# Two mixer blocks (retention, Fourier, RWKV, mLSTM) and an expert lookup

A Trainium2 kernel in Tile, and a series of changes to it. Each change is traced through the code, then its result is given.

The kernel carries 256 tokens of width 1024 through `block1`, `block2` and an expert stage, with the matrix products shown in fp32 or in high and low F32R parts such as `split` and `scaling` make. TensorE matmuls and transposes write PSUM tiles of `[P, 512]` F32, one bank each, from tags "b" and "d" with four slots each; ScalarE and VectorE copy or combine them into SBUF. `_Slots` hands out SBUF buffers by size class (2048, 4096 and 8192 bytes per partition) and takes them back in `free`. In `block1` a loop over eight heads forms retention scores, and in `rwkv` a loop over two 128-token blocks inverts triangular matrices held as two 64-token diagonal blocks, level by level, with `turn` transposing between levels. All waits between engines, and all slot handovers, are generated from the tiles that each instruction reads and writes.

## The inputs

The reference program's inputs, by name, type and shape:

~~~text
x: float32 [1, 256, 1024]
c: float32 [1, 1024]
ctx: float32 [1, 256, 1024]
c_ctx: float32 [1024]
w_mod: float32 [1, 1024, 6144]
b_mod: float32 [1, 6144]
norm1_w: float32 [1, 1024]
w_in: float32 [1, 1024, 3584]
ret_decay_f: float32 [1, 8]
ret_decay_b: float32 [1, 8]
w_ret_out: float32 [1, 1024, 1024]
w_four_out: float32 [1, 512, 1024]
w_branch_gate: float32 [1, 1024, 2048]
b_branch_gate: float32 [1, 2048]
w_out: float32 [1, 1024, 1024]
norm2_w: float32 [1, 1024]
w_up: float32 [1, 1024, 5632]
conv_w: float32 [1, 3, 5632]
conv_b: float32 [1, 5632]
w_down: float32 [1, 2816, 1024]
final_norm_w: float32 [1024]
norm1_g_2: float32 [1, 1024]
w_in_2: float32 [1, 1024, 5896]
rw_mu_2: float32 [1, 1792]
rw_w0_2: float32 [1, 512]
rw_w_up_2: float32 [1, 64, 512]
rw_a0_2: float32 [1, 512]
rw_a_up_2: float32 [1, 64, 512]
rw_g_up_2: float32 [1, 128, 512]
rw_k_k_2: float32 [1, 512]
rw_k_a_2: float32 [1, 512]
rw_r_k_2: float32 [1, 8, 64]
rw_gn_w_2: float32 [1, 512]
rw_gn_b_2: float32 [1, 512]
ml_conv_q_w_2: float32 [1, 4, 512]
ml_conv_q_b_2: float32 [1, 512]
ml_conv_k_w_2: float32 [1, 4, 512]
ml_conv_k_b_2: float32 [1, 512]
ml_b_i_2: float32 [1, 4]
ml_b_f_2: float32 [1, 4]
ml_norm_w_2: float32 [1, 512]
gate_b_2: float32 [1, 2048]
p_rw_2: float32 [1, 512, 1024]
p_ml_2: float32 [1, 512, 1024]
w_out_2: float32 [1, 1024, 1024]
norm2_g_2: float32 [1, 1024]
peer_w_q_2: float32 [1, 1024, 2048]
peer_sub_keys_2: float32 [1, 8, 2, 128, 128]
peer_u_2: float32 [1, 16384, 1024]
peer_v_2: float32 [1, 16384, 1024]
final_g_2: float32 [1024]
~~~

## The kernel

This version passes the check below. Parts that the changes do not touch are left out, as marked.

~~~python
import math
from contextlib import ExitStack
import numpy as np
import concourse.bass as bass
import concourse.tile as tile
from concourse import mybir
from concourse._compat import with_exitstack
F32 = mybir.dt.float32
F32R = mybir.dt.float32r
BF16 = mybir.dt.bfloat16
U32 = mybir.dt.uint32
AF = mybir.ActivationFunctionType
ALU = mybir.AluOpType
AX = mybir.AxisListType
PSUM = bass.MemoryType.PSUM
P = 128
T = 256
D = 1024
KT = D // P
NB = T // P
RH = 8
FFN = 2816
NUP = 11
TOPK = 16
PH = 8
START = "ssssmqmmmnnnnqffhssssxqlfcqfqf"
GATES = 8
HEADS = (27, 28, 30, 32)
RING = 8
BESIDE = (("v", 1), ("o", 1), ("q", 1), ("k", 1), ("g0", 2), ("g1", 2), ("g2", 1), ("g3", 1))
EPS = 1e-6
def _blob(parts):
    cols, off, arrs = {}, 0, []
    for name, a in parts:
        a = np.asarray(a, np.float32)
        full = np.zeros((P, int(np.prod(a.shape[1:]))), np.float32)
        full[: a.shape[0]] = a.reshape(a.shape[0], -1)
        cols[name] = (off, a.shape)
        off += full.shape[1]
        arrs.append(full)
    return np.ascontiguousarray(np.concatenate(arrs, axis=1)), cols
def _consts1():
    p = np.arange(P)
# ... lines 44 to 46 left out
    col = (t % 64).astype(np.float32)
    ang = np.concatenate([row[:, None] * inv, col[:, None] * inv], axis=-1).astype(np.float32)
    cos = np.cos(ang).astype(np.float32).T[p % 32]
    sin = np.sin(ang).astype(np.float32).T[p % 32]
    rot = np.zeros((P, P), np.float32)
    for m in range(P):
        if m % 64 < 32:
            rot[m + 32, m] = -1.0
        else:
            rot[m - 32, m] = 1.0
    al = 2 * np.pi * np.outer(t, t) / T
    dl = np.concatenate([np.cos(al)[:, :129], np.sin(al)[:, 1:128]], axis=1) / 16.0
    ad = 2 * np.pi * np.outer(p, p) / P
    dd = np.concatenate([np.cos(ad), -np.sin(ad), np.sin(ad)], axis=1) / math.sqrt(P)
    global _DFT
    _DFT = np.ascontiguousarray(np.concatenate([dl[:P], dl[P:], dd], axis=1).astype(np.float32))
    c = np.arange(384)[None, :] - 128 - p[:, None]
    return [
        ("rot", rot), ("cos", cos), ("sin", sin),
        ("toepa", np.maximum(c, 0)), ("toepb", np.maximum(-c, 0)),
        ("ip1", np.tile(t + 1, (P, 1))), ("rev", np.tile(T - t, (P, 1))),
    ]
def _consts2():
    p = np.arange(P)
    t = np.arange(T)
    same = (p[:, None] // 64) == (p[None, :] // 64)
    strict = same & (p[:, None] < p[None, :])
    incl = same & (p[:, None] <= p[None, :])
    lev = []
    for s in (1, 2, 4, 8, 16, 32):
        i, j = p[:, None], p[None, :]
        lev.append((i // (2 * s) == j // (2 * s)) & (i % (2 * s) >= s) & (j % (2 * s) < s))
    hs = np.zeros((P, 4, 8))
    for tl in range(4):
        hs[p, tl, 2 * tl + p // 64] = 1
    hst = np.zeros((8, 4, P))
    for tl in range(4):
        hst[2 * tl + p // 64, tl, p] = 1
    sel4 = np.zeros((4, 4, P))
    for h in range(4):
        sel4[h, h, :] = 1
    fsel = np.zeros((8, 4))
    for h in range(4):
        fsel[4 + h, h] = 1
    return [
        ("bones", same),
        ("rwmask", np.stack([strict, incl], axis=1)),
        ("lev", np.stack(lev[1:], axis=1)),
        ("lev1t", lev[0].T),
        ("hs", hs), ("hst", hst), ("sel4", sel4), ("fsel", fsel),
        ("reset", np.tile((t % 64 != 0), (P, 1))),
        ("causal", p[:, None] <= p[None, :]),
    ]
def _cols(v):
    return np.asarray(v).reshape(-1, P).T
def _vec1(i):
    lk = np.arange(P)[:, None] + P * np.arange(2)[None, :]
    parts = [
        ("bmod", _cols(i["b_mod"][0])), ("n1w", _cols(i["norm1_w"][0])), ("n2w", _cols(i["norm2_w"][0])),
        ("fnw", _cols(i["final_norm_w"])), ("bbg", _cols(i["b_branch_gate"][0])),
        ("cw", np.stack([_cols(i["conv_w"][0, j]) for j in range(3)], axis=1)),
        ("cb", _cols(i["conv_b"][0])),
        ("dfp", _cols(np.repeat(i["ret_decay_f"][0], 64))), ("dbp", _cols(np.repeat(i["ret_decay_b"][0], 64))),
        ("dfr", np.broadcast_to(i["ret_decay_f"][0], (P, 8))), ("dbr", np.broadcast_to(i["ret_decay_b"][0], (P, 8))),
        ("cv", np.stack([_cols(i["c"][0]), _cols(i["c_ctx"])], axis=2)),
        ("wl", np.stack([255 - lk, lk], axis=1)),
    ]
    return parts
def _vec2(i):
    g = lambda n: i[n + "_2"][0]
    parts = [
        ("n1g", _cols(g("norm1_g"))), ("mu", _cols(g("rw_mu"))), ("w0", _cols(g("rw_w0"))),
        ("a0", _cols(g("rw_a0"))), ("kk", _cols(g("rw_k_k"))), ("ka", _cols(g("rw_k_a"))),
        ("rk", _cols(g("rw_r_k").reshape(-1))), ("gnw", _cols(g("rw_gn_w"))), ("gnb", _cols(g("rw_gn_b"))),
        ("cqw", np.stack([_cols(g("ml_conv_q_w")[j]) for j in range(4)], axis=1)), ("cqb", _cols(g("ml_conv_q_b"))),
        ("ckw", np.stack([_cols(g("ml_conv_k_w")[j]) for j in range(4)], axis=1)), ("ckb", _cols(g("ml_conv_k_b"))),
        ("mnw", _cols(g("ml_norm_w"))), ("gb", _cols(g("gate_b"))), ("n2g", _cols(g("norm2_g"))),
        ("bi", g("ml_b_i").reshape(4, 1)), ("bf", g("ml_b_f").reshape(4, 1)),
    ]
    return parts
def _chunks(w, width=512):
    k, n = w.shape
    return np.ascontiguousarray(w.reshape(k // P, P, n // width, width).transpose(2, 1, 0, 3))
def _layout(i):
# ... lines 131 to 134 left out
    io = np.ascontiguousarray(np.stack([np.eye(P), np.ones((P, P)), np.ones((P, P)), np.tile(np.arange(P), (P, 1))], axis=1).astype(np.float32))
    ft = lambda x: np.ascontiguousarray(x.T.reshape(KT, P, T).transpose(1, 0, 2))
    wup = i["w_up"][0]
    wup = np.concatenate([np.concatenate([wup[:, j * 256:(j + 1) * 256], wup[:, FFN + j * 256:FFN + (j + 1) * 256]], axis=1)
                          for j in range(NUP)], axis=1)
    w2 = i["w_in_2"][0]
    a = {
        "xt": ft(i["x"][0]), "ct": ft(i["ctx"][0]),
        "vec1": v1, "con1": k1, "cv2": v2, "io": io, "dft": _DFT,
        "lora": np.ascontiguousarray(np.concatenate(
            [np.concatenate([i["rw_w_up_2"][0], i["rw_a_up_2"][0]], axis=0), i["rw_g_up_2"][0]], axis=1)),
        "wmod": _chunks(i["w_mod"][0]), "win": _chunks(i["w_in"][0]),
        "wro": _chunks(i["w_ret_out"][0]), "wfo": _chunks(i["w_four_out"][0]),
# ... lines 148 to 160 left out
def pulls(work, n):
    def f():
        for _ in range(n):
            next(work, None)
    return f
class _Slots:
    def __init__(self, classes):
        self.classes = sorted(classes)
        self.pool = {c: pool for c, _, pool in classes}
        self.free_ = {c: [f"s{c}_{i}" for i in range(n)] for c, n, _ in classes}
        self.at = {}
    def __call__(self, shape, name, dt=F32):
        n = int(np.prod(shape[1:])) * 4
        c = next(c for c, *_ in self.classes if c >= n)
        tag = self.free_[c].pop(0)
        t = self.pool[c].tile(shape, dt, tag=tag, name=name)
        self.at[name] = (c, tag)
        return t
    def free(self, *names):
        for n in names:
            c, tag = self.at.pop(n)
            self.free_[c].append(tag)
class _Builder:
    def __init__(self, tc, a, v1c, v2c, out, dbg):
        self.tc, self.nc, self.a, self.out, self.dbg = tc, tc.nc, a, out, dbg
        self.v1c, self.v2c = v1c, v2c
        self.busy = False
        self.ahead = []
    def dump(self, name, ap):
        if self.dbg is not None and name in self.dbg:
            self.nc.sync.dma_start(self.dbg[name], ap)
    def ps(self, name, dt=F32):
        return self.pp.tile([P, 512], dt, tag="b", name=name, bufs=4)
    def psd(self, name):
        return self.pp.tile([P, 512], F32, tag="d", name=name, bufs=4)
    def tmp(self, shape, name, dt=F32):
        n = int(np.prod(shape[1:]))
        tag, bufs = next(x[1:] for x in ((64, "t0", 8), (256, "t1", 6), (512, "t2", 4)) if x[0] >= n)
        return self.tp.tile(shape, dt, tag=tag, name=name, bufs=bufs)
    def split(self, src, h, l):
        self.nc.scalar.copy(h, src)
        self.nc.vector.tensor_sub(l, src, h.bitcast(F32))
    def weights(self, src, n=512, kts=2, raw=None):
# ... lines 204 to 206 left out
        wf = v(self.wp.tile([P, 1024], F32, tag="wf", name="wf", bufs=4) if raw is None else raw)
        wh = v(self.wp.tile([P, 1024], F32R, tag="wh", name="wh", bufs=3))
        wl = v(self.wp.tile([P, 1024], F32R, tag="wl", name="wl", bufs=3))
# ... lines 210 to 213 left out
    def mm_b(self, ps, w, xs, k0, kts, c0, start, stop, n=P):
        nc, (xh, xl), (wh, wl) = self.nc, xs, w
        for k in range(kts):
            s, e = start and k == 0, stop and k == kts - 1
            p, q = wh[:, k, c0:c0 + n], wl[:, k, c0:c0 + n]
            nc.tensor.matmul(ps, p, xh[:, k0 + k, :], start=s, stop=False, skip_group_check=True)
            nc.tensor.matmul(ps, p, xl[:, k0 + k, :], start=False, stop=False, skip_group_check=True)
            nc.tensor.matmul(ps, q, xh[:, k0 + k, :], start=False, stop=e, skip_group_check=True)
    def mm_a(self, ps, w, xs, k0, kts, b, n, start, stop):
        nc, (xh, xl), (wh, wl) = self.nc, xs, w
        for k in range(kts):
            s, e = start and k == 0, stop and k == kts - 1
            x, y = xh[:, k0 + k, b * P:(b + 1) * P], xl[:, k0 + k, b * P:(b + 1) * P]
            nc.tensor.matmul(ps, x, wh[:, k, :n], start=s, stop=False)
            nc.tensor.matmul(ps, x, wl[:, k, :n], start=False, stop=False)
            nc.tensor.matmul(ps, y, wh[:, k, :n], start=False, stop=e)
    def lin(self, src, kts, n, bs=(), as_=(), beside=None):
        for _ in self.lin_units(src, kts, n, bs, as_, beside):
            pass
# ... lines 233 to 307 left out
    def scaling(self, xt, mul, h, l):
        nc = self.nc
        for k in range(KT):
            nc.scalar.activation(h[:, k], xt[:, k], AF.Copy, scale=mul[:, k:k + 1])
            nc.vector.scalar_tensor_tensor(l[:, k], xt[:, k], mul[:, k:k + 1], h[:, k].bitcast(F32), op0=ALU.mult, op1=ALU.subtract)
            yield
    def normed(self, xt, r, mul, add):
        h, l = (self.hp.tile([P, KT, T], F32R, tag=i, name="hx" + i) for i in "hl")
        return (h, l), self.norming(xt, r, mul, add, h, l)
    def blob(self, src, cols, name, tag, width, queue=None):
        t = self.cp.tile([P, width], F32, tag=tag, name=name)
        (queue or self.nc.sync).dma_start(t[:, :src.shape[1]], src)
        def get(n):
            o, shp = cols[n]
            w = int(np.prod(shp[1:]))
            ap = t[:shp[0], o:o + w]
            if len(shp) == 3:
                ap = ap.rearrange("p (a b) -> p a b", a=shp[1])
            return ap
# ... lines 327 to 341 left out
    def block1(self, xt):
        nc, tc, a, S = self.nc, self.tc, self.a, self.S
        V = self.V1
# ... lines 345 to 347 left out
        cs = cp.tile([P, KT, 2], F32, name="cs")
        nc.scalar.activation(cs, V("cv"), AF.Silu)
        mod = cp.tile([P, 48], F32, name="mod")
        modc = cp.tile([P, 16], F32, name="modc")
        def mod_load(j, k0):
            wf = self.wp.tile([P, 1024], F32, tag="wf", name="wf", bufs=4).rearrange("p (k n) -> p k n", k=2)
            nc.sync.dma_start(wf, a["wmod"][j][:, k0:k0 + 2])
            return wf
        cs2 = cp.tile([P, KT, 4], F32R, name="cs2")
# ... lines 357 to 402 left out
        m1 = cp.tile([P, 2, KT], F32, name="m1")
        def scales(j):
            js = slice(4 * j, 4 * j + 4)
            for i, m in enumerate((mod, modc)):
                nc.vector.scalar_tensor_tensor(m1[:, i, js], m[:, 8 + 4 * j:12 + 4 * j], 1.0, V("n1w")[:, js], op0=ALU.add, op1=ALU.mult)
# ... lines 408 to 410 left out
        lgp = cp.tile([P, 2, 4], F32, name="lgp")
        lgr = cp.tile([P, 2, 8], F32, name="lgr")
# ... lines 413 to 418 left out
        wctx = cp.tile([P, 2, 2, 8], F32, name="wctx")
# ... lines 420 to 423 left out
        f2 = cp.tile([P, KT], F32, name="f2")
# ... lines 425 to 439 left out
        def fcopy(ps, b):
            nc.scalar.copy(f[:, b], ps)
# ... lines 442 to 445 left out
        for i in START:
# ... lines 447 to 454 left out
            elif i == "l":
                self.C1 = C = self.blob(a["con1"], self.v1c[1], "con1", "blob", self.wid)
            else:
                next(work[i], None)
        late = self.norming(xct, rc, m1[:, 1], modc[:, 0:8], *hc)
        kt = S([P, 4, T], "kt")
        kw = S([P, 2, 2, 512], "kw")
        def kctx(ps, b):
            ps = ps.rearrange("p (h d) -> p h d", h=8)
            for i in range(2):
                nc.vector.tensor_mul(kw[:, i, b].rearrange("p (h d) -> p h d", h=8), ps,
                                     wctx[:, i, b, :, None].to_broadcast([P, 8, 64]))
        units = iter(range(1000))
        def beside():
            n = next(units)
            if n < 12 or n % 2 == 0:
                next(rest, None)
        self.lin(a["win"][1], KT, 512, bs=[(hx, self.rope(kt, 1.0))], as_=[(hc, kctx)], beside=pulls(late, 2))
        S.free("xct")
        v = S([P, 2, D], "v")
        vc = S([P, 2, D], "vc")
        for j in range(2):
            def copy_to(dst, j=j):
                def f(ps, b):
                    nc.scalar.copy(dst[:, b, j * 512:(j + 1) * 512], ps)
                return f
            self.lin(a["win"][2 + j], KT, 512, as_=[(hc, copy_to(vc)), (hx, copy_to(v))], beside=beside)
        S.free("hch", "hcl")
        st = S([P, 2, RH, P], "st")
        nc.gpsimd.memset(st[64:, :, ::2], 0.0)
        nc.gpsimd.memset(st[:64, :, 1::2], 0.0)
        for i in range(2):
            r = slice(64 * i, 64 * i + 64)
            nc.gpsimd.tensor_copy(qz[i][r], qt[r])
        for i in range(2):
            ps = self.ps("psst").rearrange("p (a e) -> p a e", a=4)
            for h in range(RH):
                for b in range(2):
                    nc.tensor.matmul(ps[64 * (h % 2):64 * (h % 2) + 64, h // 2, :], kw[:, i, b, h * 64:(h + 1) * 64],
                                     vc[:, b, h * P:(h + 1) * P], start=b == 0, stop=b == 1)
            for b in range(2):
                r = slice(64 * b, 64 * b + 64)
                nc.scalar.copy(st[r, i, b::2], ps[r])
        next(rest)
        S.free("kw", "vc")
        self.dump("qt", qt)
        self.dump("kt", kt)
        self.dump("st", st)
        stat = cp.tile([P, 2, RH, 2], F32, name="stat")
        o = S([P, 2, D], "o")
        for h in range(RH):
            if h % 2 == 0:
                qd = self.tmp([P, 2, T], "qd")
                for i, n in enumerate(("ip1", "rev")):
                    nc.scalar.activation(qd[:, i], C(n), AF.Exp, scale=lgp[:, i, h // 2:h // 2 + 1])
                    nc.vector.tensor_mul(qd[:, i], qd[:, i], qt[:, h // 2])
            e = self.tmp([P, 384], "toe")
            nc.vector.tensor_scalar(e, C("toepb"), lgr[:, 1, h:h + 1], None, op0=ALU.mult)
            nc.vector.scalar_tensor_tensor(e, C("toepa"), lgr[:, 0, h:h + 1], e, op0=ALU.mult, op1=ALU.add)
            nc.scalar.activation(e, e, AF.Exp)
            nc.vector.tensor_add(e[:, 128:256], e[:, 128:256], ident)
            ps = self.ps("pssc").rearrange("p (a t) -> p a t", a=2)
            pt = self.tmp([P, 2, T], "pt")
            for j in range(2):
                nc.tensor.matmul(ps[:, j], kt[:, h // 2, j * P:(j + 1) * P], qz[h % 2][:, h // 2, :], start=True, stop=True)
                nc.vector.tensor_mul(pt[:, j], ps[:, j], e[:, 128:384] if j == 0 else e[:, 0:256])
            po = self.ps("pso")
            for b in range(2):
                q = po[:, b * P:(b + 1) * P]
                for j in range(2):
                    nc.tensor.matmul(q, pt[:, j, b * P:(b + 1) * P], v[:, j, h * P:(h + 1) * P], start=j == 0, stop=False)
                for i in range(2):
                    nc.tensor.matmul(q, qd[:, i, b * P:(b + 1) * P], st[:, i, h], start=False, stop=i == 1)
            for b in range(2):
                bs = self.tmp([P, 6], "bs")
                nc.vector.bn_stats(bs, po[:, b * P:(b + 1) * P])
                nc.vector.bn_aggr(stat[:, b, h], bs)
            nc.scalar.copy(o[:, :, h * P:(h + 1) * P], po[:, :256].rearrange("p (b e) -> p b e", b=2))
        self.dump("o", o)
        S.free("v", "kt", "qt", "st", "qz0", "qz1")
        gs = S([P, 2, D], "gs")
        for j in range(2):
            def silu(ps, b, j=j):
                nc.scalar.activation(gs[:, b, j * 512:(j + 1) * 512], ps, AF.Silu)
# ... lines 539 to 541 left out
        for j in range(4):
            def gates(ps, n0, j=j):
                for i in range(2):
                    n = 4 * j + n0 + i
                    nc.scalar.activation((gr if n < 8 else gf)[:, n % 8], ps[:, i], AF.Sigmoid, bias=V("bbg")[:, n:n + 1])
            self.lin(a["wbg"][j], KT, 512, bs=[(hx, gates)], beside=beside)
        foh = S([P, 4, T], "foh", F32R)
        fol = S([P, 4, T], "fol", F32R)
        dl = self.tmp([P, 2, T], "dl")
        nc.gpsimd.dma_start(dl, a["dft"][:, :512].rearrange("p (b t) -> p b t", b=2))
        dd = self.tmp([P, 3, P], "dd")
        nc.gpsimd.dma_start(dd, a["dft"][:, 512:].rearrange("p (a e) -> p a e", a=3))
        for g in range(4):
            ps = self.ps("psf")
            for b in range(2):
                nc.tensor.matmul(ps[:, :T], f[:, b, g * P:(g + 1) * P], dl[:, b], start=b == 0, stop=b == 1)
            s = self.tmp([P, 2, T], "fs")
            nc.scalar.copy(s[:, 0], ps[:, :T])
            nc.vector.tensor_copy(s[:, 1, :127], ps[:, 127:0:-1])
            nc.vector.tensor_copy(s[:, 1, 127:254], ps[:, 255:128:-1])
            pz = self.ps("psz")
            for i, (w, x) in enumerate(((0, s[:, 0, :129]), (0, s[:, 1, :127]), (1, s[:, 0, 129:]), (2, s[:, 1, 127:254]))):
                o0, o1 = ((0, 129), (129, 256), (1, 128), (129, 256))[i]
                nc.tensor.matmul(pz[:, o0:o1], dd[:, w], x, start=i == 0, stop=i > 1, skip_group_check=True)
            self.split(pz[:, :T], foh[:, g], fol[:, g])
        S.free("f")
        rs = cp.tile([P, 2, RH], F32, name="rs8")
        nc.scalar.activation(rs, stat[:, :, :, 1], AF.Sqrt, bias=self.eps)
# ... lines 570 to 576 left out
        roh, rol = (self.hp.tile([P, KT, T], F32R, tag=i, name="ro" + i) for i in "hl")
# ... lines 578 to 586 left out
        sums = self.squares(xt, last=3, warm=True)
        def half():
            yield beside()
            yield beside()
            for _ in range(2):
                for _ in range(2):
                    next(sums)
                yield beside()
        half = pulls(half(), 1)
        for j in range(2):
            def yout(ps, n0, j=j):
                for i in range(2):
                    n = 4 * j + n0 + i
                    nc.vector.scalar_tensor_tensor(xt[:, n], ps[:, i], mod[:, 16 + n:17 + n], xt[:, n], op0=ALU.mult, op1=ALU.add)
# ... lines 601 to 605 left out
        m2 = cp.tile([P, KT], F32, name="m2")
# ... lines 607 to 611 left out
        def down(j, fh, fl):
            for k in range(2):
                w = self.weights(a["wdn"][j][:, k:k + 1], D, 1)
                for n in range(8):
                    self.mm_b(acc[n // 2][:, n % 2], w, (fh[:, k:k + 1], fl[:, k:k + 1]), 0, 1, n * P,
                              j == 0 and k == 0 and n % 2 == 0, j == NUP - 1 and k == 1)
            S.free("fh%d" % j, "fl%d" % j)
# ... lines 619 to 625 left out
            def conv(ps, n0, j=j):
                cv = self.tmp([P, 2, T], "cv")
                for i in range(2):
                    n = (0 if n0 == 0 else 22) + 2 * j + i
                    nc.scalar.activation(cv[:, i], ps[:, i], AF.Identity, bias=cb[:, n:n + 1], scale=cw[:, 1, n:n + 1])
                    nc.vector.scalar_tensor_tensor(cv[:, i, 1:], ps[:, i, :T - 1], cw[:, 0, n:n + 1], cv[:, i, 1:], op0=ALU.mult, op1=ALU.add)
                    nc.vector.scalar_tensor_tensor(cv[:, i, :T - 1], ps[:, i, 1:], cw[:, 2, n:n + 1], cv[:, i, :T - 1], op0=ALU.mult, op1=ALU.add)
                act[n0] = cv
# ... lines 634 to 651 left out
            def first(ps, n0, j=j):
                n = 4 * j + n0
                nc.vector.tensor_mul(gf[:, n:n + 2], ps, gf[:, n:n + 2])
# ... lines 655 to 659 left out
            def second(ps, n0, j=j):
                n = 4 * j + n0
                nc.vector.tensor_mul(gr[:, n:n + 2], ps, gr[:, n:n + 2])
                nc.vector.tensor_add(gr[:, n:n + 2], gr[:, n:n + 2], gf[:, n:n + 2])
                self.split(gr[:, n:n + 2], mh[:, n:n + 2], ml[:, n:n + 2])
            self.lin(one[0][j], one[1], 512, bs=[(x, second)], beside=beside)
        return mh, ml
    def block2(self, xt, C, V):
        nc, tc, a, S = self.nc, self.tc, self.a, self.S
        gp, f = self.cp, self.V1("fnw")
        fn = gp.tile([P, KT], F32, name="fn")
# ... lines 671 to 676 left out
        def early():
            for n in ("mq", "mk", "og"):
                pre[n] = S([P, 4, T], n)
            for n in ("gr", "gf"):
                pre[n] = S([P, KT, T], n)
# ... lines 682 to 684 left out
        va = self.va = self.cp.tile([P, 2, 4, P + 1], F32, name="va")
        nc.vector.memset(va[:, :, :, P:], 1.0)
        gr, gf = pre["gr"], pre["gf"]
        def vcopy(ps, b):
            nc.scalar.copy(va[:, b, :, :P], ps.rearrange("p (h d) -> p h d", h=4))
        def osig(ps, n0):
            nc.scalar.activation(pre["og"][:, n0:n0 + 2], ps, AF.Sigmoid)
        def gates(j):
            def f(ps, n0):
                for i in range(2):
                    n = 4 * j + n0 + i
                    nc.scalar.activation((gr if n < 8 else gf)[:, n % 8], ps[:, i], AF.Sigmoid, bias=V("gb")[:, n:n + 1])
            return f
# ... lines 698 to 710 left out
        def last():
            for _ in chain:
                pass
            return self.ym
# ... lines 715 to 722 left out
        th, tl = (self.hp.tile([P, KT, T], F32R, tag=i, name="hx" + i) for i in "hl")
# ... lines 724 to 726 left out
            def yout(ps, n0, j=j):
                n = 4 * j + n0
                nc.vector.tensor_add(xt[:, n:n + 2], ps, xt[:, n:n + 2])
# ... lines 730 to 746 left out
    def rwkv(self, hx, soon, xt, r, C, V):
        nc, tc, a, S = self.nc, self.tc, self.a, self.S
        ident, rp = self.ident, self.cp
        omu = rp.tile([P, 14], F32, name="omu")
        nc.vector.tensor_scalar(omu, V("mu"), -1.0, 1.0, op0=ALU.mult, op1=ALU.add)
        def shift(dst, m0, by=None):
            def consume(ps, n0):
                if by is not None:
                    u = self.tmp([P, 2, T], "zu")
                    nc.vector.tensor_mul(u, ps, by[:, None, :].to_broadcast([P, 2, T]))
                    ps = u
                for i in range(2):
                    d, m = dst[:, n0 + i], m0 + n0 + i
                    nc.scalar.activation(d, ps[:, i], AF.Copy, scale=omu[:, m:m + 1])
                    nc.vector.scalar_tensor_tensor(d[:, 1:], ps[:, i, :T - 1], V("mu")[:, m:m + 1], d[:, 1:], op0=ALU.mult, op1=ALU.add)
# ... lines 762 to 799 left out
        bz = [S([P, 4, 4, 64], "bz%d" % b) for b in range(2)]
        bon, vs = at, lw
        oka = rp.tile([P, 4], F32, name="oka")
        nc.vector.tensor_scalar(oka, V("ka"), -1.0, 1.0, op0=ALU.mult, op1=ALU.add)
        pend = rp.tile([P, 4, 4], F32, name="pend")
        sp = lambda x: x.rearrange("p (b t) -> p b t", b=2)
        half = lambda x: x.rearrange("p (c t) -> p c t", c=2)
        for n in range(4):
            c = math.exp(-0.5)
            cl = self.tmp([P, T], "cl")
            nc.vector.tensor_tensor_scan(cl, C("reset"), lw[:, n], 0.0, op0=ALU.mult, op1=ALU.add)
            pm = self.tmp([P, T], "pm")
            nc.vector.tensor_sub(pm, cl, lw[:, n])
            nc.scalar.activation(pm, pm, AF.Exp, scale=-c)
            pd = self.tmp([P, T], "pd")
            nc.scalar.activation(pd, cl, AF.Exp, scale=-c)
            nc.scalar.activation(cl, cl, AF.Exp, scale=c)
            nc.scalar.copy(pend[:, n], pd.rearrange("p (c t) -> p c t", c=4)[:, :, 63])
            ps = self.ps("psn")
            nc.tensor.matmul(ps[:, :T], C("hst")[:, n], nr, start=True, stop=True)
            nc.vector.tensor_mul(kk[:, n], kk[:, n], ps[:, :T])
            nc.vector.tensor_mul(kr[:, n, :, 0], sp(kk[:, n]), sp(pm))
            nc.vector.tensor_mul(kr[:, n, :, 1], sp(zr[:, n]), sp(pd))
            bt = self.tmp([P, T], "bt")
            nc.vector.tensor_mul(bt, kk[:, n], at[:, n])
            for b in range(2):
                bs = slice(b * P, (b + 1) * P)
                nc.vector.tensor_mul(bz[b][:, n, ::3], half(bt[:, bs]), half(cl[:, bs]))
            nc.scalar.activation(at[:, n], at[:, n], AF.Identity, bias=oka[:, n:n + 1], scale=V("ka")[:, n:n + 1])
            nc.vector.tensor_mul(zk[:, n], zk[:, n], at[:, n])
# ... lines 830 to 834 left out
            for b in range(2):
                bs = slice(b * P, (b + 1) * P)
                nc.vector.tensor_mul(bz[b][:, n, 1:3], half(zk[:, n, bs]), half(cl[:, bs]))
                for c in range(2):
                    nc.scalar.copy(vs[:, n, b * P + c * 64:b * P + c * 64 + 64], zv[:, n, b * P + 64 - c * 64:b * P + P - c * 64])
            yield
        S.free("kkn", "zr", "zk", "zv")
        zs = [self.cp.tile([P, 4, 64], F32, name="zs%d" % i) for i in range(4)]
        nc.vector.memset(zs[0], 0.0)
        yt = S([P, 4, T], "yt")
        mts = [S([P, 4, 4, P], "mt%d" % i) for i in range(2)]
        mt = lambda h, i: mts[h // 4][:, h % 4, i]
        for x in mts:
            nc.gpsimd.memset(x, 0.0)
        for b in range(2):
            bs = slice(b * P, (b + 1) * P)
            tm = {}
            for name in (("z0", "z1", "v", "q"), ("z0", "v", "q"))[b]:
                d = S([P, 4, P], "tm" + name)
                ps = self.ps("pstm").rearrange("p (a t) -> p a t", a=4)
                for n in range(4):
                    src = {"z0": bz[b][:, n, :2].rearrange("p a t -> p (a t)"), "z1": bz[b][:, n, 2:].rearrange("p a t -> p (a t)"),
                           "v": vs[:, n, bs], "q": kr[:, n, b, 0]}[name]
                    nc.tensor.transpose(ps[:, n], src, ident)
                nc.scalar.copy(d, ps)
                tm[name] = d.rearrange("p n d -> p (n d)")
            yield
            rt = S([P, RH, P], "rt")
            tt = S([P, RH, P], "tt")
            for g in range(2):
                for i in range(2):
                    rows = slice(64 * i, 64 * i + 64)
                    ps = self.ps("psmt").rearrange("p (h c a t) -> p h c a t", h=2, c=2, a=2)
                    for x in range(2):
                        n = 2 * g + x
                        for c in range(2):
                            nc.tensor.matmul(ps[:, x, c], bz[b][rows, n, 2 * c:2 * c + 2].rearrange("p a t -> p (a t)"),
                                             kr[rows, n, b, :, c * 64:c * 64 + 64], start=True, stop=True)
                    for c in range(2):
                        for k in range(2):
                            r0 = 64 * (c ^ k)
                            src = slice(r0, r0 + 64)
                            nc.vector.tensor_mul(mts[g][src, i::2, 2 * k:2 * k + 2, c * 64:c * 64 + 64], ps[src, :, c],
                                                 C("rwmask")[src, None, :, r0:r0 + 64].to_broadcast([64, 2, 2, 64]))
                yield
            def turn():
                for g in range(2):
                    ps = self.ps("pstt").rearrange("p (a t) -> p a t", a=4)
                    for y in range(4):
                        nc.tensor.transpose(ps[:, y], rt[:, 4 * g + y], ident)
                    nc.scalar.copy(tt[:, 4 * g:4 * g + 4], ps)
            idb = ident[:, None, :].to_broadcast([P, 4, P])
            for g in range(2):
                ys = slice(4 * g, 4 * g + 4)
                nc.vector.tensor_mul(rt[:, ys], mts[g][:, :, 0], C("lev1t")[:, None, :].to_broadcast([P, 4, P]))
                nc.vector.tensor_sub(rt[:, ys], idb, rt[:, ys])
            turn()
            yield
            for lv in range(1, 6):
                for g in range(2):
                    ys = slice(4 * g, 4 * g + 4)
                    ps = self.ps("psq").rearrange("p (a t) -> p a t", a=4)
                    for y in range(4):
                        nc.tensor.matmul(ps[:, y], mt(4 * g + y, 0), tt[:, 4 * g + y], start=True, stop=True)
                    q = self.tmp([P, 4, P], "q")
                    nc.vector.tensor_mul(q, ps, C("lev")[:, lv - 1, None, :].to_broadcast([P, 4, P]))
                    p2 = self.ps("psr2").rearrange("p (a t) -> p a t", a=4)
                    for y in range(4):
                        nc.tensor.matmul(p2[:, y], q[:, y], rt[:, 4 * g + y], start=True, stop=True)
                    nc.vector.tensor_sub(rt[:, ys], rt[:, ys], p2)
                if lv < 5:
                    turn()
                yield
            ktt = S([P, 4, P], "ktt")
            u = S([P, 512], "u")
            uv = S([P, 512], "uv")
            ps = self.ps("psk").rearrange("p (n t) -> p n t", n=4)
            pm = self.ps("psm2")
            for h in range(RH):
                hs = slice(h * 64, (h + 1) * 64)
                nc.tensor.matmul(ps[64 * (h % 2):64 * (h % 2) + 64, h // 2], tm["q"][:, hs], rt[:, h], start=True, stop=True)
                nc.tensor.matmul(pm[:, hs], mt(h, 2), tm["v"][:, hs], start=True, stop=True)
            nc.scalar.copy(ktt, ps)
            nc.scalar.copy(u, pm)
            pu = self.ps("psu")
            for h in range(RH):
                hs = slice(h * 64, (h + 1) * 64)
                nc.tensor.matmul(pu[:, hs], rt[:, h], u[:, hs], start=True, stop=True)
            nc.scalar.activation(uv, pu, AF.Copy, scale=-1.0)
            yield
            for half in range(2):
                ch = 2 * b + half
                tr = slice(64 * half, 64 * half + 64)
                if ch == 0:
                    nc.vector.tensor_copy(u[tr], uv[tr])
                else:
                    split2 = lambda x: x.rearrange("p (n a d) -> p a n d", n=4, a=2)
                    for i in range(2):
                        ps = self.ps("psu").rearrange("p (n d) -> p n d", n=8)
                        rows = slice(64 * i, 64 * i + 64)
                        for n in range(4):
                            nc.tensor.matmul(ps[tr, n], ktt[rows, n, tr], zs[ch][rows, n], start=True, stop=True)
                        nc.vector.tensor_sub(split2(u)[tr, i], split2(uv)[tr, i], ps[tr, :4])
                if ch < 3:
                    z = zs[ch + 1]
                    for i, (y, tx) in enumerate(((tm["v"], slice(64 - 64 * half, P - 64 * half)), (u, tr))):
                        ps = self.ps("psz2").rearrange("p (n d) -> p n d", n=8)
                        for h in range(RH):
                            rows = slice(64 * (h % 2), 64 * (h % 2) + 64)
                            hs = slice(h * 64, (h + 1) * 64)
                            nc.tensor.matmul(ps[rows, h // 2], tm["z%d" % half][tx, hs], y[tx, hs], start=True, stop=True)
                        nc.vector.tensor_add(z, ps[:, :4], z if i else zs[ch])
                    nc.vector.tensor_mul(z, z, pend[:, :, ch:ch + 1].to_broadcast([P, 4, 64]))
                yield
            py = [self.ps("psy").rearrange("p (n t) -> p n t", n=4) for _ in range(2)]
            at2 = lambda h: (slice(64 * (h % 2), 64 * (h % 2) + 64), h // 2, slice(h * 64, (h + 1) * 64))
            for h in range(RH):
                rows, n, hs = at2(h)
                nc.tensor.matmul(py[h % 2][rows, n], tm["v"][:, hs], mt(h, 3), start=n == 0, stop=False, skip_group_check=True)
                nc.tensor.matmul(py[h % 2][rows, n], u[:, hs], mt(h, 1), start=False, stop=False, skip_group_check=True)
            for h in range(RH):
                rows, n, hs = at2(h)
                for half in range(2):
                    tr = slice(64 * half, 64 * half + 64)
                    nc.tensor.matmul(py[h % 2][rows, n, tr], zs[2 * b + half][rows, n], kr[rows, n, b, 1, tr], start=False,
                                     stop=n == 3 and half == 1, skip_group_check=True)
            for i in range(2):
                rows = at2(i)[0]
                nc.scalar.copy(yt[rows, :, bs], py[i][rows])
            S.free("tmz0", *(("tmz1",) if b == 0 else ()), "tmv", "tmq", "rt", "tt", "ktt", "u", "uv")
        S.free("kr", "bz0", "bz1", "lw", "mt0", "mt1")
        yrh = S([P, 4, T], "yrh", F32R)
        yrl = S([P, 4, T], "yrl", F32R)
        pv = self.ps("psgv")
        for n in range(4):
            y = yt[:, n]
            ps = self.ps("psgn")
            nc.tensor.matmul(ps[:, :T], C("bones"), y, start=True, stop=True)
            nc.vector.scalar_tensor_tensor(y, ps[:, :T], -1.0 / 64, y, op0=ALU.mult, op1=ALU.add)
            sq = self.tmp([P, T], "sqg")
            nc.scalar.activation(sq, y, AF.Square)
            nc.tensor.matmul(pv[:8, :T], C("hs")[:, n], sq, start=n == 0, stop=n == 3)
            if n % 2:
                yield
# ... lines 979 to 991 left out
        self.dump("yrw", yt)
        S.free("yt", "at", "grw")
        self.yr = yrh, yrl
    def rwkv_first(self, zl, zk, z, C, V):
        nc, a, S = self.nc, self.a, self.S
        lora = self.wp.tile([P, 1024], F32, tag="wf", name="lora", bufs=4)
        nc.sync.dma_start(lora, a["lora"])
        nc.scalar.activation(zl[:64, 0], zl[:64, 0], AF.Tanh)
        nc.scalar.activation(zl[:, 1], zl[:, 1], AF.Sigmoid)
        lw = S([P, 4, T], "lw")
        at = S([P, 4, T], "at")
        gt = S([P, 4, T], "grw")
        for n in range(4):
            cs = slice(n * P, (n + 1) * P)
            ps = self.ps("psl")
            nc.tensor.matmul(ps[:, :T], lora[:64, cs], zl[:64, 0], start=True, stop=True)
            nc.scalar.activation(lw[:, n], ps[:, :T], AF.Sigmoid, bias=V("w0")[:, n:n + 1])
            ps = self.ps("psl")
            nc.tensor.matmul(ps[:, :T], lora[64:, cs], zl[64:, 0], start=True, stop=True)
            nc.scalar.activation(at[:, n], ps[:, :T], AF.Sigmoid, bias=V("a0")[:, n:n + 1])
            ps = self.ps("psl")
            nc.tensor.matmul(ps[:, :T], lora[:, 512 + n * P:512 + (n + 1) * P], zl[:, 1], start=True, stop=True)
            nc.scalar.copy(gt[:, n], ps[:, :T])
            if n % 2:
                yield
# ... lines 1017 to 1024 left out
        nr = self.cp.tile([8, T], F32, name="nr")
# ... lines 1026 to 1030 left out
    def ml_gates(self, hx, C, V):
# ... lines 1032 to 1050 left out
        rho = mp.tile([4, T], F32, name="rho")
# ... lines 1052 to 1054 left out
        gc = mp.tile([P, 2, 2, 4], F32, name="gc")
# ... lines 1056 to 1077 left out
    def mlstm(self, C, V):
# ... lines 1079 to 1082 left out
        den = self.den = mp.tile([P, 2, 4], F32, name="den")
        stat = self.mstat = mp.tile([P, 2, 4, 2], F32, name="mstat")
# ... lines 1085 to 1111 left out
    def mlstm_end(self, V):
# ... lines 1113 to 1116 left out
        vr = mp.tile([P, 2, 4], F32, name="vr")
# ... lines 1118 to 1140 left out
    def first_queries(self, xt):
        nc = self.nc
        self.acc = [[self.ps("acc") for _ in range(2)] for _ in range(NB)]
        qs, sk, ss = (self.wp.tile([P, 1024], F32, tag="wf", name=n, bufs=4).rearrange("p (a t) -> p a t", t=P) for n in "qks")
# ... lines 1145 to 1148 left out
            def cq(ps, n0):
                nc.scalar.copy(q, ps)
# ... lines 1151 to 1164 left out
    def k2(self, shape, name, dt=F32):
        return self.kp.tile(shape, dt, tag="k", name=name, bufs=4)
    def ksm(self, shape, name, dt=F32):
        return self.kp.tile(shape, dt, tag="m", name=name, bufs=12)
# ... lines 1169 to 1171 left out
        def best(v, i, x):
            nc.vector.max(v[:, 0:8], x)
            nc.vector.max_index(i[:, 0:8], v[:, 0:8], x)
            nc.vector.match_replace(x, v[:, 0:8], x, neg)
            nc.vector.max(v[:, 8:16], x)
            nc.vector.max_index(i[:, 8:16], v[:, 8:16], x)
# ... lines 1178 to 1222 left out
    def experts(self):
        nc, a, kp, bp = self.nc, self.a, self.kp, self.bp
        ident, acc = self.ident, self.acc
        self.rows = [bp.tile([P, PH, TOPK], U32, name="rows%d" % b) for b in range(NB)]
        self.gate = [bp.tile([P, PH, TOPK], F32, name="gate%d" % b) for b in range(NB)]
        self.r = bp.tile([P, NB], F32, name="r")
        hn = bp.tile([P, NB, D], F32, name="hn")
        n2 = bp.tile([P, 2 * D], F32, tag="uv", name="n2", bufs=RING)[:, :D]
        nc.sync.dma_start(n2, a["n2r"].to_broadcast([P, D]))
        def factors():
            ss = self.ksm([P, NB, 2], "ss")
            for b in range(NB):
                for c in range(2):
                    nc.scalar.activation(hn[:, b, c * 512:(c + 1) * 512], acc[b][c], AF.Square, accum_out=ss[:, b, c:c + 1])
            nc.vector.tensor_add(self.r, ss[:, :, 0], ss[:, :, 1])
            nc.scalar.activation(self.r, self.r, AF.Sqrt, bias=self.eps, scale=1.0 / D)
            nc.vector.reciprocal(self.r, self.r)
        def tokens(b):
            for c in range(2):
                cs = slice(c * 512, (c + 1) * 512)
                nc.vector.scalar_tensor_tensor(hn[:, b, cs], acc[b][c], self.r[:, b:b + 1], n2[:, cs], op0=ALU.mult, op1=ALU.mult)
        heads = ((0, 1), (1, 1), (2, 2), (4, 2), (6, 2))
        def keys(h0, nh):
            sk = self.wp.tile([P, 1024], F32, tag="wf", name="sk", bufs=4)[:, :2 * nh * P].rearrange("p (a t) -> p a t", t=P)
            nc.sync.dma_start(sk, a["skt"][:, 2 * h0:2 * h0 + 2 * nh])
            return sk
        def scores(q, sk, h0, nh):
            r = []
            for b in range(NB):
# ... lines 1252 to 1254 left out
                s = kp.tile([P, 4, P], F32, tag="s", name="s", bufs=3)
# ... lines 1256 to 1263 left out
            def cq(ps, n0):
                nc.scalar.copy(q[n0 // 2], ps)
# ... lines 1266 to 1280 left out
        def choose(n, b):
            for p in choices[n][b]:
                if p:
                    done.add((n, b))
                yield
# ... lines 1286 to 1288 left out
        def fetch():
            w = next(ready, None)
            if w is None:
                return
            n, b, h, k = w
            while (n, b) not in done:
                advance(0)
            tiles[w] = t = bp.tile([P, 2 * D], F32, tag="uv", name="uv", bufs=RING)
            nc.gpsimd.indirect_dma_start(t, None, a["uv"], bass.IndirectOffsetOnAxis(ap=self.rows[b][:, h, k:k + 1], axis=0))
        def use(w):
            n, b, h, k = w
            t = tiles.pop(w)
            act = kp.tile([P, 1], F32, tag="a", name="act", bufs=6)
# ... lines 1302 to 1304 left out
            dg = kp.tile([P, P], F32, tag="dg", name="dg", bufs=6)
# ... lines 1306 to 1346 left out
        fg = self.wp.tile([P, 1024], F32, tag="wf", name="fg", bufs=4)
# ... lines 1348 to 1367 left out
def tile_blocks(ctx, tc, a, v1c, v2c, out, dbg=None):
    nc = tc.nc
    k = _Builder(tc, a, v1c, v2c, out, dbg)
    gp = k.gp = ctx.enter_context(tc.tile_pool(name="g", bufs=1))
    k.hp = ctx.enter_context(tc.tile_pool(name="h", bufs=1))
    k.wp = ctx.enter_context(tc.tile_pool(name="wp", bufs=1))
    k.pp = ctx.enter_context(tc.tile_pool(name="pp", bufs=1, space=PSUM))
    for n, v in (("eps", EPS), ("eps_gn", 64e-5), ("eps_ml", 1e-5), ("eps2", EPS)):
        t = gp.tile([P, 1], F32, name=n)
# ... lines 1377 to 1379 left out
    io = gp.tile([P, 4, P], F32, name="io")
# ... lines 1381 to 1383 left out
    k.warm = gp.tile([P, 1], F32, name="warm")
    held = ctx.enter_context(tc.tile_pool(name="sm", bufs=1, side="right"))
    with ExitStack() as c0:
        k.cp = c0.enter_context(tc.tile_pool(name="cb", bufs=1))
        pools = [c0.enter_context(tc.tile_pool(name=n, bufs=1)) for n in ("sb", "sa")]
        k.S = _Slots([(2048, 7, pools[1]), (4096, 12, held), (8192, 6, pools[0])])
        k.tp = c0.enter_context(tc.tile_pool(name="t", bufs=1))
# ... lines 1391 to 1395 left out
        C = V = k.blob(a["cv2"], v2c, "cv2", "blob", wid, nc.gpsimd)
        k.block2(xt, C, V)
        k.first_queries(xt)
    with ExitStack() as c1:
        k.bp = c1.enter_context(tc.tile_pool(name="w", bufs=1, reuse_waits="tile"))
        k.kp = c1.enter_context(tc.tile_pool(name="k", bufs=1, reuse_waits="tile"))
        k.experts()
def kernel(**inputs):
# ... lines 1404 to 1407 left out
    aps = {n: nc.dram_tensor(f"in_{n}_dram", v.shape, mybir.dt.from_np(v.dtype), kind="ExternalInput").ap()
           for n, v in arrays.items()}
    out = nc.dram_tensor("out_0_dram", (1, T, D), F32, kind="ExternalOutput").ap()
# ... lines 1411 to 1415 left out
~~~

## The check

Each version is built for the chip and then run in the instruction-level simulator with its race detector on. The run must end, and the outputs must be finite and agree with the reference within bounds. A version can fail by a data race (a PSUM bank conflict among them), a semaphore race, a deadlock, NaN or inf, wrong values, a read of memory that it has not written, or a refusal by the build. The simulator fills memory that was never written with NaN and refuses most reads of bytes that still belong to an earlier tile. Tile gives a tile its slot at its first write; tiles of one tag take their slots in the order in which the code first writes them, while other ready work may be reordered; a deadlock over slots is found when the kernel is built.

## Change 1, to the kernel above

~~~diff
--- before.py
+++ after.py
@@ -76,6 +76,7 @@
     for s in (1, 2, 4, 8, 16, 32):
         i, j = p[:, None], p[None, :]
         lev.append((i // (2 * s) == j // (2 * s)) & (i % (2 * s) >= s) & (j % (2 * s) < s))
+    half = lambda x: np.concatenate([x[:64, :64], x[64:, 64:]], axis=0)
     hs = np.zeros((P, 4, 8))
     for tl in range(4):
         hs[p, tl, 2 * tl + p // 64] = 1
@@ -91,8 +92,8 @@
     return [
         ("bones", same),
         ("rwmask", np.stack([strict, incl], axis=1)),
-        ("lev", np.stack(lev[1:], axis=1)),
-        ("lev1t", lev[0].T),
+        ("lev", np.stack([half(x) for x in lev[1:]], axis=1)),
+        ("lev1t", half(lev[0].T)), ("id64", half(np.eye(P))),
         ("hs", hs), ("hst", hst), ("sel4", sel4), ("fsel", fsel),
         ("reset", np.tile((t % 64 != 0), (P, 1))),
         ("causal", p[:, None] <= p[None, :]),
@@ -846,6 +847,9 @@
         mt = lambda h, i: mts[h // 4][:, h % 4, i]
         for x in mts:
             nc.gpsimd.memset(x, 0.0)
+        qz = S([P, 2, 4, P], "qz")
+        nc.gpsimd.memset(qz, 0.0)
+        chunks = [slice(64 * c, 64 * c + 64) for c in range(2)]
         for b in range(2):
             bs = slice(b * P, (b + 1) * P)
             tm = {}
@@ -859,8 +863,8 @@
                 nc.scalar.copy(d, ps)
                 tm[name] = d.rearrange("p n d -> p (n d)")
             yield
-            rt = S([P, RH, P], "rt")
-            tt = S([P, RH, P], "tt")
+            rtt = S([P, 2, RH, 64], "rtt")
+            rt, tt = rtt[:, 0], rtt[:, 1]
             for g in range(2):
                 for i in range(2):
                     rows = slice(64 * i, 64 * i + 64)
@@ -879,29 +883,33 @@
                 yield
             def turn():
                 for g in range(2):
-                    ps = self.ps("pstt").rearrange("p (a t) -> p a t", a=4)
+                    ps = [self.ps("pstt").rearrange("p (a t) -> p a t", t=64) for _ in chunks]
                     for y in range(4):
-                        nc.tensor.transpose(ps[:, y], rt[:, 4 * g + y], ident)
-                    nc.scalar.copy(tt[:, 4 * g:4 * g + 4], ps)
-            idb = ident[:, None, :].to_broadcast([P, 4, P])
+                        for c, r in enumerate(chunks):
+                            nc.tensor.transpose(ps[c][:64, y], rt[r, 4 * g + y], ident[r, r])
+                    for c, r in enumerate(chunks):
+                        nc.scalar.copy(tt[r, 4 * g:4 * g + 4], ps[c][:64, :4])
+            idb = C("id64")[:, None, :].to_broadcast([P, 4, 64])
             for g in range(2):
                 ys = slice(4 * g, 4 * g + 4)
-                nc.vector.tensor_mul(rt[:, ys], mts[g][:, :, 0], C("lev1t")[:, None, :].to_broadcast([P, 4, P]))
+                for r in chunks:
+                    nc.vector.tensor_mul(rt[r, ys], mts[g][r, :, 0, r], C("lev1t")[r, None, :].to_broadcast([64, 4, 64]))
                 nc.vector.tensor_sub(rt[:, ys], idb, rt[:, ys])
             turn()
             yield
             for lv in range(1, 6):
                 for g in range(2):
                     ys = slice(4 * g, 4 * g + 4)
-                    ps = self.ps("psq").rearrange("p (a t) -> p a t", a=4)
+                    ps = self.ps("psq").rearrange("p (a t) -> p a t", t=64)
                     for y in range(4):
                         nc.tensor.matmul(ps[:, y], mt(4 * g + y, 0), tt[:, 4 * g + y], start=True, stop=True)
-                    q = self.tmp([P, 4, P], "q")
-                    nc.vector.tensor_mul(q, ps, C("lev")[:, lv - 1, None, :].to_broadcast([P, 4, P]))
-                    p2 = self.ps("psr2").rearrange("p (a t) -> p a t", a=4)
+                    q = qz[:, g]
+                    for r in chunks:
+                        nc.vector.tensor_mul(q[r, :, r], ps[r, :4], C("lev")[r, lv - 1, None, :].to_broadcast([64, 4, 64]))
+                    p2 = self.ps("psr2").rearrange("p (a t) -> p a t", t=64)
                     for y in range(4):
                         nc.tensor.matmul(p2[:, y], q[:, y], rt[:, 4 * g + y], start=True, stop=True)
-                    nc.vector.tensor_sub(rt[:, ys], rt[:, ys], p2)
+                    nc.vector.tensor_sub(rt[:, ys], rt[:, ys], p2[:, :4])
                 if lv < 5:
                     turn()
                 yield
@@ -912,14 +920,17 @@
             pm = self.ps("psm2")
             for h in range(RH):
                 hs = slice(h * 64, (h + 1) * 64)
-                nc.tensor.matmul(ps[64 * (h % 2):64 * (h % 2) + 64, h // 2], tm["q"][:, hs], rt[:, h], start=True, stop=True)
                 nc.tensor.matmul(pm[:, hs], mt(h, 2), tm["v"][:, hs], start=True, stop=True)
+            nc.scalar.copy(u, pm)
+            for r in chunks:
+                for h in range(RH):
+                    nc.tensor.matmul(ps[64 * (h % 2):64 * (h % 2) + 64, h // 2, r], tm["q"][r, h * 64:(h + 1) * 64], rt[r, h], start=True, stop=True)
             nc.scalar.copy(ktt, ps)
-            nc.scalar.copy(u, pm)
             pu = self.ps("psu")
-            for h in range(RH):
-                hs = slice(h * 64, (h + 1) * 64)
-                nc.tensor.matmul(pu[:, hs], rt[:, h], u[:, hs], start=True, stop=True)
+            for r in chunks:
+                for h in range(RH):
+                    hs = slice(h * 64, (h + 1) * 64)
+                    nc.tensor.matmul(pu[r, hs], rt[r, h], u[r, hs], start=True, stop=True)
             nc.scalar.activation(uv, pu, AF.Copy, scale=-1.0)
             yield
             for half in range(2):
@@ -961,8 +972,8 @@
             for i in range(2):
                 rows = at2(i)[0]
                 nc.scalar.copy(yt[rows, :, bs], py[i][rows])
-            S.free("tmz0", *(("tmz1",) if b == 0 else ()), "tmv", "tmq", "rt", "tt", "ktt", "u", "uv")
-        S.free("kr", "bz0", "bz1", "lw", "mt0", "mt1")
+            S.free("tmz0", *(("tmz1",) if b == 0 else ()), "tmv", "tmq", "rtt", "ktt", "u", "uv")
+        S.free("kr", "bz0", "bz1", "lw", "mt0", "mt1", "qz")
         yrh = S([P, 4, T], "yrh", F32R)
         yrl = S([P, 4, T], "yrl", F32R)
         pv = self.ps("psgv")
~~~

The change stores `rt` and `tt` as 64-wide halves in one `rtt`, adds a zeroed `qz`, and splits the transposes in `turn` and the matmuls into "psk" and `pu` by row half. Two things are to be checked: whether matmuls of the two row halves never write the same bank and partitions of "psk" at once, and whether `qz` stays zero off its diagonal blocks.

"psk" is one `[P, 512]` F32 tile, so one 2 KiB bank. Its loops are `for r in chunks:` outside and `for h in range(RH):` inside. The stationary operand `tm["q"][r, h * 64:(h + 1) * 64]` starts at partition 0 in the first pass and 64 in the second, which makes two row tiles. The output partitions, `64 * (h % 2)` onward, depend on `h` alone, so even heads of both passes write partitions 0-63.

The first pass ends with `h` = 6 and 7, and the second pass starts with `h` = 0 on partitions 0-63. No other engine's instruction stands between; `nc.scalar.copy(ktt, ps)` follows all 16 matmuls. Queue order does not separate different row tiles of one tiling mode. The Trainium skill (PSUM — Partial Sum Buffer) says that two row tiles writing one bank and quadrant collide unless software orders them, and these write 64 columns each. Disjoint columns do not help.

`qz` is cleared once, and its only later writer uses `q[r, :, r]`, the diagonal blocks, so that place holds. The "psk" writes race.

Verdict: it fails with a data race.

Result: the version failed with a data race.

~~~text
PsumBankConflict: PSUM bank conflict (core 0): PE WRITE(psk_6854) and the earlier PE WRITE(psk_6854) both use PSUM bank 3, partitions 0-31, and nothing orders them: the earlier instruction is PE instruction #4330 and engine PE is only synchronized with PE instructions through #4315. PSUM collision: two Tensor Engine matmuls from different row tiles (stationary operands at SBUF partitions 0 and 64, tiling mode 64x64) write the same PSUM bank quadrant (partitions 0-63 and 0-63) without ordering. The PE array runs different row tiles of one tiling mode concurrently; on trn2 this is NRT error 1004 (PSUM_COLLISION) at 4 or more fp32 columns per matmul and silently wrong sums at 1-2 columns. Order the two with a semaphore wait, or put them on different banks. (neuron-cc's scheduler fences such pairs, in a pass concourse does not run; Tile serializes the accesses to each PSUM bank.)
[cut]
~~~

## Change 2, to the kernel above

~~~diff
--- before.py
+++ after.py
@@ -76,6 +76,7 @@
     for s in (1, 2, 4, 8, 16, 32):
         i, j = p[:, None], p[None, :]
         lev.append((i // (2 * s) == j // (2 * s)) & (i % (2 * s) >= s) & (j % (2 * s) < s))
+    half = lambda x: np.concatenate([x[:64, :64], x[64:, 64:]], axis=0)
     hs = np.zeros((P, 4, 8))
     for tl in range(4):
         hs[p, tl, 2 * tl + p // 64] = 1
@@ -91,8 +92,8 @@
     return [
         ("bones", same),
         ("rwmask", np.stack([strict, incl], axis=1)),
-        ("lev", np.stack(lev[1:], axis=1)),
-        ("lev1t", lev[0].T),
+        ("lev", np.stack([half(x) for x in lev[1:]], axis=1)),
+        ("lev1t", half(lev[0].T)), ("id64", half(np.eye(P))),
         ("hs", hs), ("hst", hst), ("sel4", sel4), ("fsel", fsel),
         ("reset", np.tile((t % 64 != 0), (P, 1))),
         ("causal", p[:, None] <= p[None, :]),
@@ -846,6 +847,9 @@
         mt = lambda h, i: mts[h // 4][:, h % 4, i]
         for x in mts:
             nc.gpsimd.memset(x, 0.0)
+        qz = S([P, 2, 4, P], "qz")
+        nc.gpsimd.memset(qz, 0.0)
+        chunks = [slice(64 * c, 64 * c + 64) for c in range(2)]
         for b in range(2):
             bs = slice(b * P, (b + 1) * P)
             tm = {}
@@ -859,8 +863,8 @@
                 nc.scalar.copy(d, ps)
                 tm[name] = d.rearrange("p n d -> p (n d)")
             yield
-            rt = S([P, RH, P], "rt")
-            tt = S([P, RH, P], "tt")
+            rtt = S([P, 2, RH, 64], "rtt")
+            rt, tt = rtt[:, 0], rtt[:, 1]
             for g in range(2):
                 for i in range(2):
                     rows = slice(64 * i, 64 * i + 64)
@@ -879,47 +883,55 @@
                 yield
             def turn():
                 for g in range(2):
-                    ps = self.ps("pstt").rearrange("p (a t) -> p a t", a=4)
+                    ps = [self.ps("pstt").rearrange("p (a t) -> p a t", t=64) for _ in chunks]
                     for y in range(4):
-                        nc.tensor.transpose(ps[:, y], rt[:, 4 * g + y], ident)
-                    nc.scalar.copy(tt[:, 4 * g:4 * g + 4], ps)
-            idb = ident[:, None, :].to_broadcast([P, 4, P])
+                        for c, r in enumerate(chunks):
+                            nc.tensor.transpose(ps[c][:64, y], rt[r, 4 * g + y], ident[r, r])
+                    for c, r in enumerate(chunks):
+                        nc.scalar.copy(tt[r, 4 * g:4 * g + 4], ps[c][:64, :4])
+            idb = C("id64")[:, None, :].to_broadcast([P, 4, 64])
             for g in range(2):
                 ys = slice(4 * g, 4 * g + 4)
-                nc.vector.tensor_mul(rt[:, ys], mts[g][:, :, 0], C("lev1t")[:, None, :].to_broadcast([P, 4, P]))
+                for r in chunks:
+                    nc.vector.tensor_mul(rt[r, ys], mts[g][r, :, 0, r], C("lev1t")[r, None, :].to_broadcast([64, 4, 64]))
                 nc.vector.tensor_sub(rt[:, ys], idb, rt[:, ys])
             turn()
             yield
             for lv in range(1, 6):
                 for g in range(2):
                     ys = slice(4 * g, 4 * g + 4)
-                    ps = self.ps("psq").rearrange("p (a t) -> p a t", a=4)
+                    ps = self.ps("psq").rearrange("p (a t) -> p a t", t=64)
                     for y in range(4):
                         nc.tensor.matmul(ps[:, y], mt(4 * g + y, 0), tt[:, 4 * g + y], start=True, stop=True)
-                    q = self.tmp([P, 4, P], "q")
-                    nc.vector.tensor_mul(q, ps, C("lev")[:, lv - 1, None, :].to_broadcast([P, 4, P]))
-                    p2 = self.ps("psr2").rearrange("p (a t) -> p a t", a=4)
+                    q = qz[:, g]
+                    for r in chunks:
+                        nc.vector.tensor_mul(q[r, :, r], ps[r, :4], C("lev")[r, lv - 1, None, :].to_broadcast([64, 4, 64]))
+                    p2 = self.ps("psr2").rearrange("p (a t) -> p a t", t=64)
                     for y in range(4):
                         nc.tensor.matmul(p2[:, y], q[:, y], rt[:, 4 * g + y], start=True, stop=True)
-                    nc.vector.tensor_sub(rt[:, ys], rt[:, ys], p2)
+                    nc.vector.tensor_sub(rt[:, ys], rt[:, ys], p2[:, :4])
                 if lv < 5:
                     turn()
                 yield
             ktt = S([P, 4, P], "ktt")
             u = S([P, 512], "u")
             uv = S([P, 512], "uv")
-            ps = self.ps("psk").rearrange("p (n t) -> p n t", n=4)
             pm = self.ps("psm2")
             for h in range(RH):
                 hs = slice(h * 64, (h + 1) * 64)
-                nc.tensor.matmul(ps[64 * (h % 2):64 * (h % 2) + 64, h // 2], tm["q"][:, hs], rt[:, h], start=True, stop=True)
                 nc.tensor.matmul(pm[:, hs], mt(h, 2), tm["v"][:, hs], start=True, stop=True)
-            nc.scalar.copy(ktt, ps)
             nc.scalar.copy(u, pm)
+            pk = [self.ps("psk").rearrange("p (n t) -> p n t", t=64) for _ in chunks]
+            for h in range(RH):
+                for c, r in enumerate(chunks):
+                    nc.tensor.matmul(pk[c][64 * (h % 2):64 * (h % 2) + 64, h // 2], tm["q"][r, h * 64:(h + 1) * 64], rt[r, h], start=True, stop=True)
+            for c, r in enumerate(chunks):
+                nc.scalar.copy(ktt[:, :, r], pk[c][:, :4])
             pu = self.ps("psu")
             for h in range(RH):
-                hs = slice(h * 64, (h + 1) * 64)
-                nc.tensor.matmul(pu[:, hs], rt[:, h], u[:, hs], start=True, stop=True)
+                for r in chunks:
+                    hs = slice(h * 64, (h + 1) * 64)
+                    nc.tensor.matmul(pu[r, hs], rt[r, h], u[r, hs], start=True, stop=True)
             nc.scalar.activation(uv, pu, AF.Copy, scale=-1.0)
             yield
             for half in range(2):
@@ -961,8 +973,8 @@
             for i in range(2):
                 rows = at2(i)[0]
                 nc.scalar.copy(yt[rows, :, bs], py[i][rows])
-            S.free("tmz0", *(("tmz1",) if b == 0 else ()), "tmv", "tmq", "rt", "tt", "ktt", "u", "uv")
-        S.free("kr", "bz0", "bz1", "lw", "mt0", "mt1")
+            S.free("tmz0", *(("tmz1",) if b == 0 else ()), "tmv", "tmq", "rtt", "ktt", "u", "uv")
+        S.free("kr", "bz0", "bz1", "lw", "mt0", "mt1", "qz")
         yrh = S([P, 4, T], "yrh", F32R)
         yrl = S([P, 4, T], "yrl", F32R)
         pv = self.ps("psgv")
~~~

The change packs `rt` and `tt` as 64-wide diagonal blocks in `rtt`, keeps `q` in a zeroed `qz`, and gives each row half its own PSUM tile in `turn` and `pk`. Two things are to be checked: whether matmuls of different row halves always write different banks or partitions, and whether the slots of tag "b" and of `S` suffice for the new tiles.

In `turn`, half `c` transposes into `ps[c][:64, y]`, and the two entries of `ps` are separate one-bank tiles; `pk[c]` splits the `ktt` matmuls the same way. "psq" and "psr2" take stationary operands on all 128 partitions, `mt(4 * g + y, 0)` and `q[:, y]`, so they have no row halves. `pu` is shared, but half `r` writes `pu[r, hs]`: partitions 0-63 or 64-127, different quadrants. A bank passes to a later tile only after the reads out of the earlier one, and those reads wait for its matmuls. So no two row halves meet in one bank and quadrant.

Tag "b" has four slots. Each pair in `turn` and in `pk` needs two and is copied out by the next lines; "psm2" reaches `u` before `pk` is written. No tile there waits for a later one.

In `S`, `rt` and `tt` took 8·128·4 = 4096 bytes each. `rtt` is 2·8·64·4 = 4096 and `qz` 2·4·128·4 = 4096, so two slots of that class replace two, and `qz` is freed before `yrh` is taken.

Verdict: it passes the check.

Result: the version passed the check.

## Change 3, on top of change 2

~~~diff
--- before.py
+++ after.py
@@ -504,6 +504,7 @@
         stat = cp.tile([P, 2, RH, 2], F32, name="stat")
         o = S([P, 2, D], "o")
         for h in range(RH):
+            rows = slice(64 * (h % 2), 64 * (h % 2) + 64)
             if h % 2 == 0:
                 qd = self.tmp([P, 2, T], "qd")
                 for i, n in enumerate(("ip1", "rev")):
@@ -517,7 +518,7 @@
             ps = self.ps("pssc").rearrange("p (a t) -> p a t", a=2)
             pt = self.tmp([P, 2, T], "pt")
             for j in range(2):
-                nc.tensor.matmul(ps[:, j], kt[:, h // 2, j * P:(j + 1) * P], qz[h % 2][:, h // 2, :], start=True, stop=True)
+                nc.tensor.matmul(ps[:, j], kt[rows, h // 2, j * P:(j + 1) * P], qt[rows, h // 2, :], start=True, stop=True)
                 nc.vector.tensor_mul(pt[:, j], ps[:, j], e[:, 128:384] if j == 0 else e[:, 0:256])
             po = self.ps("pso")
             for b in range(2):
~~~

The change computes each head's scores from the 64 partitions `rows` of `kt` and `qt`, instead of all 128 partitions of `kt` and the zero-padded `qz`. Two things are to be checked: whether `kt[rows, h // 2]` and `qt[rows, h // 2]` hold exactly head `h`'s rows, and whether matmuls of neighbouring heads, on different row halves, write different banks.

The copy `nc.gpsimd.tensor_copy(qz[i][r], qt[r])` uses `r = slice(64 * i, 64 * i + 64)`, so the padded `qz[h % 2]` carried `qt` only on the 64 partitions that `rows` now names. Its other half is written in lines left out, and must hold zeros for the version before to be right. Those zeros cancelled the other 64 rows of `kt`. Contracting `kt[rows, h // 2, j * P:(j + 1) * P]` with `qt[rows, h // 2, :]` sums the same 64 products and drops only zero terms. Both operands start at the same partition, 0 or 64, and `qt` is freed only after the head loop, by the line that also frees "kt".

Each head takes its own tile with `self.ps("pssc")`, 512 F32 per partition, one bank. The two matmuls `j` = 0 and 1 of a head share `rows`, so they come from one row tile. The next head uses the other half and a new tile of tag "b". That tile is another bank, unless head `h`'s slot was handed over, which needs both `nc.vector.tensor_mul(pt[:, j], ps[:, j], ...)` reads finished; those wait for head `h`'s matmuls. Different row halves therefore never write one bank together.

Verdict: it passes the check.

Result: the version passed the check.

## Change 4, on top of change 2

~~~diff
--- before.py
+++ after.py
@@ -883,12 +883,11 @@
                 yield
             def turn():
                 for g in range(2):
-                    ps = [self.ps("pstt").rearrange("p (a t) -> p a t", t=64) for _ in chunks]
-                    for y in range(4):
-                        for c, r in enumerate(chunks):
-                            nc.tensor.transpose(ps[c][:64, y], rt[r, 4 * g + y], ident[r, r])
+                    ps = self.ps("pstt").rearrange("p (c a t) -> p c a t", c=2, a=4)
                     for c, r in enumerate(chunks):
-                        nc.scalar.copy(tt[r, 4 * g:4 * g + 4], ps[c][:64, :4])
+                        for y in range(4):
+                            nc.tensor.transpose(ps[:64, c, y], rt[r, 4 * g + y], ident[r, r])
+                        nc.scalar.copy(tt[r, 4 * g:4 * g + 4], ps[:64, c])
             idb = C("id64")[:, None, :].to_broadcast([P, 4, 64])
             for g in range(2):
                 ys = slice(4 * g, 4 * g + 4)
@@ -916,20 +915,19 @@
             ktt = S([P, 4, P], "ktt")
             u = S([P, 512], "u")
             uv = S([P, 512], "uv")
+            ps = self.ps("psk").rearrange("p (n t) -> p n t", n=4)
             pm = self.ps("psm2")
             for h in range(RH):
                 hs = slice(h * 64, (h + 1) * 64)
                 nc.tensor.matmul(pm[:, hs], mt(h, 2), tm["v"][:, hs], start=True, stop=True)
             nc.scalar.copy(u, pm)
-            pk = [self.ps("psk").rearrange("p (n t) -> p n t", t=64) for _ in chunks]
-            for h in range(RH):
-                for c, r in enumerate(chunks):
-                    nc.tensor.matmul(pk[c][64 * (h % 2):64 * (h % 2) + 64, h // 2], tm["q"][r, h * 64:(h + 1) * 64], rt[r, h], start=True, stop=True)
-            for c, r in enumerate(chunks):
-                nc.scalar.copy(ktt[:, :, r], pk[c][:, :4])
+            for r in chunks:
+                for h in range(RH):
+                    nc.tensor.matmul(ps[64 * (h % 2):64 * (h % 2) + 64, h // 2, r], tm["q"][r, h * 64:(h + 1) * 64], rt[r, h], start=True, stop=True)
+            nc.scalar.copy(ktt, ps)
             pu = self.ps("psu")
-            for h in range(RH):
-                for r in chunks:
+            for r in chunks:
+                for h in range(RH):
                     hs = slice(h * 64, (h + 1) * 64)
                     nc.tensor.matmul(pu[r, hs], rt[r, h], u[r, hs], start=True, stop=True)
             nc.scalar.activation(uv, pu, AF.Copy, scale=-1.0)
~~~

The change puts both row halves' transposes in `turn` into one "pstt" tile, copying each half out in turn, and both halves' matmuls for `ktt` into one "psk" tile with a single copy. Two things are to be checked: whether the second half's transposes write "pstt" only after the first half's have finished, and whether the two halves' matmuls never write the same partitions of "psk" at once.

"pstt" is 2·4·64 = 512 F32, one bank, and both halves write its partitions 0-63. Inside `for c, r in enumerate(chunks):` the line `nc.scalar.copy(tt[r, 4 * g:4 * g + 4], ps[:64, c])` stands between the two sets of transposes. The copy waits for the first half's transposes, and accesses of two engines to one bank of a tile are serialized, so the second half's transposes wait for the copy. That place holds.

"psk" is also one bank, with `for r in chunks:` outside `for h in range(RH):`. Its output partitions start at `64 * (h % 2)`, whichever half `r` is, while `tm["q"][r, h * 64:(h + 1) * 64]` starts at partition 0, then 64. After `h` = 6 and 7 of the first half comes `h` = 0 of the second, again on partitions 0-63. Here the only copy, `nc.scalar.copy(ktt, ps)`, follows all 16 matmuls, so nothing but the TensorE queue lies between. The Trainium skill (TensorE: Matmul & The Clock Gate) describes different row tiles running concurrently, starting about 4 ns apart. Both write the same bank and quadrant unordered: a race.

Verdict: it fails with a data race.

Result: the version failed with a data race.

~~~text
PsumBankConflict: PSUM bank conflict (core 0): PE WRITE(psk_6844) and the earlier PE WRITE(psk_6844) both use PSUM bank 1, partitions 0-31, and nothing orders them: the earlier instruction is PE instruction #4316 and engine PE is only synchronized with PE instructions through #4301. PSUM collision: two Tensor Engine matmuls from different row tiles (stationary operands at SBUF partitions 0 and 64, tiling mode 64x64) write the same PSUM bank quadrant (partitions 0-63 and 0-63) without ordering. The PE array runs different row tiles of one tiling mode concurrently; on trn2 this is NRT error 1004 (PSUM_COLLISION) at 4 or more fp32 columns per matmul and silently wrong sums at 1-2 columns. Order the two with a semaphore wait, or put them on different banks. (neuron-cc's scheduler fences such pairs, in a pass concourse does not run; Tile serializes the accesses to each PSUM bank.)
[cut]
~~~
